# A change to a kernel

A Trainium2 kernel in Tile. Each change is traced through the code before it is run; then its result is given, and at the end why.

## The inputs

From the reference program:

~~~python
D_MODEL = 2048
BATCH = 1
SEQ = 256
DEPTH = 1
D_CONV = D_MODEL // 2
CONV_GROUPS = 16
CONV_WIDTH = 3
D_ATTN = D_MODEL - D_CONV
N_HEADS = 8
HEAD_DIM = D_ATTN // N_HEADS
D_MIX = D_CONV + D_ATTN
D_IN = 4 * D_CONV + 4 * D_ATTN
MOBA_BLOCK = 256
MOBA_TOPK = 3
Q_CHUNK = 64
EPS = 1e-6
CONV_WIDTH_2 = D_MODEL // 2
CONV_KERNEL = 31
SSM_WIDTH = D_MODEL // 2
SSM_GROUP = 16
SSM_GROUPS = SSM_WIDTH // SSM_GROUP
SSM_STATE = 64
N_BRANCHES = 2
IN_WIDTH = 2 * CONV_WIDTH_2 + SSM_WIDTH + N_BRANCHES * D_MODEL
PEER_HEADS = 8
PEER_KEYS = 128
PEER_EXPERTS = PEER_KEYS * PEER_KEYS
PEER_QDIM = 256
PEER_HALF = PEER_QDIM // 2
PEER_TOPK = 16
PEER_TOKEN_BLOCK = 128
RMS_EPS = 1e-6
LN_EPS = 1e-5
DT_MIN = 1e-3
DT_MAX = 1e-1
_drawn_inputs = setup_inputs
def setup_inputs(seed=0):
    out = dict(first_inputs(seed))
    for name, value in second_inputs(seed + 1).items():
        if name != "x":
            out[name + "_2"] = value
    return out
def setup_inputs(seed=0):
    import zlib
    import numpy as np
    out = dict(_drawn_inputs(seed))
    spreads = {}
    factors = {'norm_mix_2': 3.772,
     'b_gate_2': 26.162,
     'conv_b_dw_2': 13.373,
     'conv_ln_g_2': 13.105,
     'conv_ln_b_2': 24.348,
     'ssm_a_re_2': 64.0,
     'ssm_a_im_2': 19.653,
     'ssm_log_dt_2': 20.602,
     'ssm_b_re_2': 31.662,
     'ssm_b_im_2': 31.44,
     'ssm_c_re_2': 32.6,
     'ssm_c_im_2': 30.749,
     'norm_final_2': 20.167,
     'norm_ffn_2': 13.841}
    for name, (base, spread) in spreads.items():
        noise = np.random.default_rng([zlib.crc32(name.encode()), seed]).standard_normal(out[name].shape)
        drawn = base * np.exp(spread * noise) if base else spread * noise
        out[name] = __import__('jax').numpy.asarray(drawn.astype(out[name].dtype))
    for name, factor in factors.items():
        out[name] = (out[name] * factor).astype(out[name].dtype)
    return out
~~~

## The kernel

This version passes the check below. Parts that the changes do not touch are left out, as marked.

~~~python
from contextlib import ExitStack
import numpy as np
import concourse.bass as bass
import concourse.tile as tile
from concourse import mybir
from concourse._compat import with_exitstack
from concourse.masks import make_identity
F32 = mybir.dt.float32
F32R = mybir.dt.float32r
U32 = mybir.dt.uint32
I32 = mybir.dt.int32
AF = mybir.ActivationFunctionType
ALU = mybir.AluOpType
AX = mybir.AxisListType
P = 128
T = 256
D = 2048
KT = 16
NH = 8
EPS = 1e-6
LN_EPS = 1e-5
NEG = -1e30
GROUPS = [(0, 32), (32, 32), (64, 32)]
NS_ = 96
NT = T - NS_
TPS = 2048 // NT
def FV(ap):
    return ap.bitcast(F32)
PCOLS = [
# ... lines 30 to 33 left out
NPAR = sum(n for _, n in PCOLS)
class Weave:
    def __init__(self):
        self.gens = []
        self.free = []
        self.fine = []
        self.paced = []
        self.pace, self.paced_credit = 0.76 * 2350, 0
        self.credit = 0
        self.fine_credit = 0
    def add(self, gen, free=False):
        (self.free if free else self.gens).append(gen)
# ... lines 46 to 65 left out
    def run_paced(self):
        for gen in list(self.paced):
            self.paced_credit = min(self.paced_credit + self.pace, self.pace)
            while self.paced_credit > 0:
                try:
                    cost = next(gen)
                except StopIteration:
                    self.paced.remove(gen)
                    break
                if cost is None:
                    break
                self.paced_credit -= cost
    def run_fine(self, budget):
        self.fine_credit = min(self.fine_credit + budget, budget)
        for gen in list(self.fine):
            while self.fine_credit > 0:
                try:
                    self.fine_credit -= next(gen)
                except StopIteration:
                    self.fine.remove(gen)
                    break
    def drain(self):
        while self.gens or self.free or self.fine:
            self.credit = 0
            self.run_fine(1e9)
            self.run(1e9)
        self.credit = 0
    def finish(self, gen):
        for _ in gen:
            pass
        for q in (self.gens, self.free, self.fine, self.paced):
            if gen in q:
                q.remove(gen)
@with_exitstack
def body(ctx, tc, xT, par, wst, kst, bblk, cblk, gfin, uexp, vexp, out):
    nc = tc.nc
    big = ctx.enter_context(tc.tile_pool(name="big", bufs=1))
    psp = ctx.enter_context(tc.tile_pool(name="psp", bufs=1, space=bass.MemoryType.PSUM))
    drp = ctx.enter_context(tc.tile_pool(name="drp", bufs=1, space=bass.MemoryType.DRAM))
    ctx.enter_context(tc.manual_schedule())
    S = {}
    def slots(ks, dt=F32):
        for k in ks:
            S[k] = big.tile([P, 1024 if k in (24, 25) else 2048], dt, tag=f"s{k}", name=f"s{k}")
        return [S[k] for k in ks]
    B = [psp.tile([P, 512], F32, name=f"b{i}") for i in range(8)]
    prm = big.tile([P, NPAR], F32, name="prm")
    ident = big.tile([P, P], F32, name="ident")
    onesm = big.tile([P, P], F32, name="onesm")
    mask = big.tile([P, P], F32, name="mask")
    small = big.tile([P, 128], F32, name="small")
    col, o = {}, 0
    for nm, n in PCOLS:
        col[nm] = prm[:, o:o + n]
        o += n
    RAW, HI, LO = slots(range(0, 3)), slots(range(3, 6), F32R), slots(range(6, 8), F32R)
    slots([24, 25])
    LDH, LDL = 2, 1
    WU = 192
# ... lines 125 to 130 left out
    EARLY = []
    w_free, w_slot = [], {}
    def raw_of(i):
        return RAW[i % 3] if i < WU else EARLY[i - WU] if i < WU + 3 else S[w_slot[i]]
    def raw_free(i):
        if i < WU:
            return i - 3 < ws["lo"]
        if i < WU + 3:
            return bool(EARLY)
        if i < WU + 6:
            return i - 6 < ws["lo"]
        return bool(w_free)
    def w_release(i):
        k = w_slot.pop(i, None)
        if k is not None:
            w_free.append(k)
    def w_load():
        i = ws["dma"]
        if i >= WU + 3:
            w_slot[i] = i - WU - 3 if i < WU + 6 else w_free.pop(0)
        src, dst_view = order[i]
        nc.sync.dma_start(dst_view(raw_of(i)), src)
        ws["dma"] += 1
    def w_hi():
        i = ws["hi"]
        if i not in whole:
            nc.scalar.activation(hi_of(i), raw_of(i), AF.Copy)
        ws["hi"] += 1
    def w_lo():
        i = ws["lo"]
        if i not in whole:
            nc.vector.tensor_tensor(out=lo_of(i), in0=raw_of(i), in1=FV(hi_of(i)), op=ALU.subtract)
        ws["lo"] += 1
    def w_loads():
        while ws["dma"] < len(order) and raw_free(ws["dma"]):
            w_load()
    def w_ahead(i):
        last = len(order) - 1
        w_loads()
        while ws["lo"] <= min(i + LDL, last) and ws["dma"] > ws["lo"]:
            if ws["hi"] <= ws["lo"]:
                w_hi()
            w_lo()
            w_loads()
        while ws["hi"] <= min(i + LDH, last) and ws["dma"] > ws["hi"]:
            w_hi()
# ... lines 177 to 186 left out
    TMPS = S[24]
    NRING = 4
    free_units = [S[25][:, k * T:(k + 1) * T] for k in range(4)]
    free_pairs = []
    def tmp():
        k = tcur["n"]
        tcur["n"] = (k + 1) % NRING
        return TMPS[:, k * T:(k + 1) * T]
    def hold(n=1):
        return (free_units if n == 1 else free_pairs).pop(0)
    def drop(ap, n=1):
        (free_units if n == 1 else free_pairs).append(ap)
    def step(mm, evac, budget=2600.0, fine=0.0):
        i = ws["n"]
        while pend:
            pend.pop(0)()
        w_ahead(i)
        parts = mm(raw_of(i)) if i in whole else mm(hi_of(i), lo_of(i))
        for _ in parts or ():
            weave.run_fine(fine)
        ws["n"] += 1
        if i in whole:
            w_release(i)
        pend.append(evac)
        weave.run(budget)
        weave.run_paced()
    def flush():
        while pend:
            pend.pop(0)()
    def mm_k(ps, wh, wl, xs, ks, start, stop, woff=0):
        n = len(ks)
        for j, k in enumerate(ks):
            a, b = wh[:, woff + j * P:woff + (j + 1) * P], wl[:, woff + j * P:woff + (j + 1) * P]
            xh, xl = xs(k)
            nc.tensor.matmul(ps, a, xh, start=(start and j == 0), stop=False)
            nc.tensor.matmul(ps, a, xl, start=False, stop=False)
            nc.tensor.matmul(ps, b, xh, start=False, stop=(stop and j == n - 1))
    def mm_perm(ps, wh, wl, xs, perm):
        for j, k in enumerate(perm):
            a, b = wh[:, k * P:(k + 1) * P], wl[:, k * P:(k + 1) * P]
            xh, xl = xs(k)
            nc.tensor.matmul(ps, a, xh, start=(j == 0), stop=False)
            nc.tensor.matmul(ps, a, xl, start=False, stop=False)
            nc.tensor.matmul(ps, b, xh, start=False, stop=(j == len(perm) - 1))
            if j % 4 == 3:
                yield
    def mm_wide(ps, wh, wl, xs2, perm):
        if ps.shape[-1] == T:
            yield from mm_perm(ps, wh, wl, lambda k: (xs2(k)[:, :T], xs2(k)[:, T:]), perm)
            return
        for j, k in enumerate(perm):
            a, b = wh[:, k * P:(k + 1) * P], wl[:, k * P:(k + 1) * P]
            x2 = xs2(k)
            nc.tensor.matmul(ps, a, x2, start=(j == 0), stop=False)
            nc.tensor.matmul(ps[:, :T], b, x2[:, :T], start=False, stop=(j == len(perm) - 1))
            if j % 4 == 3:
                yield
    def total(ps, dst=None):
        if ps.shape[-1] == T:
            return ps
        t = tmp()
        nc.scalar.activation(t, ps[:, T:], AF.Copy)
        dst = t if dst is None else dst
        nc.vector.tensor_tensor(out=dst, in0=ps[:, :T], in1=t, op=ALU.add)
        return dst
    def copy_to(ps, dst):
        if ps.shape[-1] == T:
            nc.scalar.activation(dst, ps, AF.Copy)
        else:
            total(ps, dst)
        return dst
    def hl2(slots):
        def f(k):
            return slots[k // 4][:, (k % 4) * 512:(k % 4 + 1) * 512]
        return f
    def hl_view(slots):
        def f(k):
            s = slots[k // 4]
            o = (k % 4) * 512
            return s[:, o:o + T], s[:, o + T:o + 512]
        return f
    def t_view(slots):
        def f(k):
            return slots[k // 8][:, (k % 8) * T:(k % 8 + 1) * T]
        return f
    def split_to(src, xh, xl):
        nc.scalar.activation(xh, src, AF.Copy)
        nc.vector.tensor_tensor(out=xl, in0=src, in1=FV(xh), op=ALU.subtract)
# ... lines 275 to 278 left out
        nc.vector.tensor_scalar(m, ps, scale, eps, op0=ALU.mult, op1=ALU.add)
# ... lines 280 to 291 left out
    rbuf = big.tile([P, T], F32, name="rbuf")
    NS = [B[6][:, 0:64], B[7][:, 0:64]]
    sqsum = big.tile([P, T], F32, name="sqsum")
    def sum_tokens(sq, start, stop):
        for tt in range(2):
            nc.tensor.matmul(NS[tt], sq[:, tt * P:(tt + 1) * P], onesm[:, 0:64], start=start, stop=stop)
    def need_sqrt():
        nc.scalar.activation(small[:, 127:128], eps_t, AF.Sqrt)
    def norm_rb(fill=None):
        c = small[:, 96:106]
        m, s, r, u = c[:, 0:2], c[:, 2:4], c[:, 4:6], c[:, 6:8]
        V = nc.vector
# ... lines 304 to 319 left out
    def norm_hl(xv, gain, hv, scratch, fill=None):
        V = nc.vector
# ... lines 322 to 361 left out
    xv = t_view(x_s)
# ... lines 363 to 375 left out
    NB = B[7]
# ... lines 377 to 390 left out
    MB = [0]
    banks = [0, 1, 2]
    def mmbank():
        MB[0] = (MB[0] + 1) % len(banks)
        return B[banks[MB[0]]][:, :T]
    def mmbank2(wide=True):
        MB[0] = (MB[0] + 1) % len(banks)
        b = B[banks[MB[0]]]
        return b if wide else b[:, :T]
    AUX = [0]
    def aux():
        AUX[0] = (AUX[0] + 1) % 2
        return B[3 + AUX[0]]
# ... lines 404 to 406 left out
        def f():
            q = copy_to(ps, sl(q_s, j))
            sq = hold()
            nc.scalar.activation(sq, q, AF.Square)
            def g():
                yield None
                for tt in range(2):
                    nc.tensor.matmul(B[5 + tt][:, j * 64:(j + 1) * 64], sq[:, tt * P:(tt + 1) * P], onesm[:, 0:64],
                                     start=True, stop=True)
                drop(sq)
            weave.add(g(), True)
        return f
    def ev_k(ps, j):
        def f():
            k = copy_to(ps, sl(k_s, j))
            sq = hold()
            nc.scalar.activation(sq, k, AF.Square)
            def g():
                yield None
                pk = aux()[:, :T]
                nc.tensor.matmul(pk, onesm, sq, start=True, stop=True)
                drop(sq)
                yield None
                s = tmp()
                nc.scalar.activation(s, pk, AF.Sqrt, scale=1.0 / P, bias=eps_t)
                r = tmp()
                nc.vector.reciprocal(r, s)
                nc.vector.scalar_tensor_tensor(
                    out=sl(k_s, j), in0=sl(k_s, j), scalar=kvec, in1=r, op0=ALU.mult, op1=ALU.mult)
                yield 2200
            weave.add(g(), True)
        return f
    def ev_v(ps, j):
        def f():
            vt = hold()
            copy_to(ps, vt)
            def g():
                yield None
                pv = NB[:, (j % 2) * T:(j % 2 + 1) * T]
                for tt in range(2):
                    nc.tensor.transpose(pv[:, tt * P:(tt + 1) * P], vt[:, tt * P:(tt + 1) * P], ident)
                drop(vt)
                yield None
                nc.scalar.activation(sl(v_s, j), pv, AF.Copy)
            weave.add(g(), True)
        return f
    ATN = B[6]
    def q_scale():
        yield None
        yield None
        t0 = small[:, 24:40]
        for tt in range(2):
            nc.scalar.activation(t0[:, tt * 8:tt * 8 + 8], B[5 + tt].rearrange("p (h c) -> p h c", h=8)[:, :, 0],
                                 AF.Sqrt, scale=1.0 / P, bias=eps_t)
        nc.vector.reciprocal(rq, t0)
        nc.vector.tensor_scalar(rq, rq, P ** -0.5, None, op0=ALU.mult)
# ... lines 463 to 511 left out
    def ev_copy(ps, dst):
        def f():
            copy_to(ps, dst)
        return f
    def ev_c(ps, j):
        def f():
            u = sl(u_s, j)
            nc.vector.tensor_tensor(out=u, in0=total(ps), in1=u, op=ALU.mult)
            def g():
                w = [col["convw"][:, j * 3 + k:j * 3 + k + 1] for k in range(3)]
                t = tmp()
                nc.vector.tensor_scalar(t, u, w[2], None, op0=ALU.mult)
                nc.vector.scalar_tensor_tensor(
                    out=t[:, 1:], in0=u[:, :T - 1], scalar=w[1], in1=t[:, 1:], op0=ALU.mult, op1=ALU.add)
                nc.vector.scalar_tensor_tensor(
                    out=t[:, 2:], in0=u[:, :T - 2], scalar=w[0], in1=t[:, 2:], op0=ALU.mult, op1=ALU.add)
                nc.scalar.activation(u, t, AF.Copy)
                yield 1300
            weave.add(g(), True)
        return f
    SQB = B[6][:, T:512]
    def ev_b(ps, j):
        def f():
            u = sl(u_s, j)
            nc.vector.tensor_tensor(out=u, in0=total(ps), in1=u, op=ALU.mult)
            sq = hold()
            nc.scalar.activation(sq, u, AF.Square)
            def g():
                yield None
                nc.tensor.matmul(SQB, onesm, sq, start=(j == 0), stop=(j == 7))
                drop(sq)
                if j == 7:
                    yield None
                    yield from rstd(SQB, 1.0 / 1024, EPS, rconv)
            weave.add(g(), True)
        return f
    rconv = big.tile([P, T], F32, name="rconv")
    def ev_z(ps, src, gain, r, j, k):
        def f():
            z = tmp()
            nc.scalar.activation(z, total(ps, z), AF.Silu)
            u = sl(src, j)
            nc.vector.scalar_tensor_tensor(
                out=u, in0=u, scalar=gain[:, j:j + 1], in1=r, op0=ALU.mult, op1=ALU.mult)
            nc.vector.tensor_tensor(out=u, in0=u, in1=z, op=ALU.mult)
            split_to(u, *yv(k))
        return f
    decay = big.tile([P, 32], F32, name="decay")
    pi2 = small[:, 63:64]
    cpr3 = [S[23][:, k * 1024:(k + 1) * 1024].rearrange("p (s c) -> p s c", s=32) for k in range(2)]
    tabd = drp.tile([32, P, 2, T], F32, name="tabd")
    nc.gpsimd.memset(pi2, float(np.pi / 2))
    def ssm_params():
        sp = S[15]
        cnt = [0]
        V = nc.vector
        def new(n=32):
            o = cnt[0]
            cnt[0] += n
            return sp[:, o:o + n]
        def ts(out, a, s1, op0, s2=None, op1=None):
            if op1 is None:
                V.tensor_scalar(out, a, s1, None, op0=op0)
            else:
                V.tensor_scalar(out, a, s1, s2, op0=op0, op1=op1)
        def tt(out, a, b, op):
            V.tensor_tensor(out=out, in0=a, in1=b, op=op)
        MAGIC = 12582912.0
        A, M_, SU = ALU.add, ALU.mult, ALU.subtract
# ... lines 581 to 639 left out
        G = nc.gpsimd.tensor_tensor
# ... lines 641 to 697 left out
        ps = mmbank2(1)
# ... lines 699 to 716 left out
    def residual_step(ps, j, xsv, ysv, perm, then=lambda j: None, last=lambda f: f()):
# ... lines 718 to 729 left out
                def f():
                    sum_tokens(sqsum, True, False)
                    sum_tokens(sq, False, True)
                    drop(sq)
# ... lines 734 to 740 left out
        ps = mmbank2(1 and j < KT - 1)
# ... lines 742 to 744 left out
    xd = drp.tile([2, P, 2048], F32, name="xd")
# ... lines 746 to 750 left out
    def bload(ct):
        nc.scalar.dma_start(bexp[ct % 2], bblk[ct])
# ... lines 753 to 761 left out
    WB, YB, LB = B[2:6], B[6], B[7]
    ncre = S[25].rearrange("p (s c) -> p s c", s=32)
    def tload(s):
        nc.scalar.dma_start(tabs[s % 4].rearrange("p (c t) -> p c t", c=2), tabd[s])
    def ssm():
# ... lines 767 to 772 left out
        M_, A, SU = ALU.mult, ALU.add, ALU.subtract
        for it in range(19):
# ... lines 775 to 795 left out
            if it >= 4 and it % 2 == 0:
                ct = (it - 4) // 2
                nc.vector.scalar_tensor_tensor(
                    out=sl(uA, ct), in0=sl(uA, ct), scalar=col["ssmd"][:, ct:ct + 1],
                    in1=YB[:, :T], op0=M_, op1=A)
            if 2 <= it < 16:
                tload(2 * it)
                tload(2 * it + 1)
            if 1 <= it < 17:
# ... lines 805 to 831 left out
                yield 3100
            else:
                yield None
        free_units.extend(units)
    def conv():
        for cp in range(4):
            while conv_ready[0] <= 2 * cp + 1:
                yield None
            cts = (2 * cp, 2 * cp + 1)
            w = lambda ct, k: col["cwdw"][:, ct * 31 + k:ct * 31 + k + 1]
            for ct in cts:
                nc.scalar.activation(sl(acc, ct), sl(glu, ct), AF.Identity, scale=w(ct, 30),
                                     bias=col["cbdw"][:, ct:ct + 1])
            for k in range(29, -1, -1):
                sh = 30 - k
# ... lines 847 to 860 left out
        for ct in range(9):
            if ct < 8:
                a = sl(acc, ct)
                nc.vector.tensor_tensor(out=a, in0=a, in1=mu, op=ALU.subtract)
                while not free_units:
                    yield None
                sq = hold()
# ... lines 868 to 877 left out
        yield from rstd(LB[:, T:], 1.0 / 1024, LN_EPS, rconv)
        cvs.extend(slots([20, 23], F32R))
        cv = hl_view(cvs)
        for ct in range(8):
# ... lines 882 to 885 left out
        for ct in range(8):
            a = sl(acc, ct)
            nc.scalar.activation(a, a, AF.Silu, scale=col["lng"][:, ct:ct + 1], bias=col["lnb"][:, ct:ct + 1])
        yield 0
        yield None
        for ct in range(8):
            nc.scalar.activation(cv(ct)[0], sl(acc, ct), AF.Copy)
            if ct in (3, 7):
                yield 0
# ... lines 895 to 900 left out
    def z_split():
        while ssm_gen in weave.gens:
            yield None
        z_s.extend(slots([19, 22], F32R))
        zv = hl_view(z_s)
        for ct in range(8):
# ... lines 907 to 909 left out
        for ct in range(8):
            nc.scalar.activation(zv(ct)[0], sl(uA, ct), AF.Copy)
            if ct == 3:
                yield 0
# ... lines 914 to 925 left out
    def ev_u(ps, j):
        def f():
            nc.scalar.activation(sl(uA, j), ps, AF.Copy)
            ssm_ready[0] += 1
        return f
    def ev_glu(ps, j):
        def f():
            s = tmp()
            nc.scalar.activation(s, ps, AF.Sigmoid)
            nc.vector.tensor_tensor(out=sl(glu, j), in0=sl(glu, j), in1=s, op=ALU.mult)
            conv_ready[0] += 1
        return f
    def ev_gate(ps, dst, j):
        def f():
            nc.scalar.activation(dst, ps, AF.Sigmoid, bias=col["bgate"][:, j:j + 1])
        return f
    allk = range(KT)
    mix = lambda: 4200.0 if ssm_gen in weave.gens else 3100.0
    proj = lambda ps: lambda wh, wl: mm_perm(ps, wh, wl, hv, allk)
    ps, ps2 = mmbank(), mmbank()
    first_tiles([ps, ps2], hv, [ev_u(ps, 0), ev_u(ps2, 1)])
    for j in range(2, 8):
        ps = mmbank()
        step(proj(ps), ev_u(ps, j), mix())
    for j in range(8):
        ps = mmbank()
        step(proj(ps), ev_copy(ps, sl(glu, j)), mix())
        ps = mmbank()
        step(proj(ps), ev_glu(ps, j), mix())
    for j in range(32):
        ps = mmbank()
        if j == 24:
            weave.finish(ssm_gen)
        step(proj(ps), ev_gate(ps, (g0 if j < 16 else g1)(j % 16), j), mix())
    weave.finish(z_gen)
    flush()
    mv, zv = hl_view(h_s), hl_view(z_s)
    x_s = slots([8, 9])
    xv = t_view(x_s)
    for c in range(2):
        nc.gpsimd.dma_start(x_s[c], xd[c])
    banks[:] = [0, 1, 2, 3]
    def ev_vg(pss, j):
        def f():
            s = tmp()
            nc.scalar.activation(s, pss[1], AF.Sigmoid)
            nc.vector.tensor_tensor(out=s, in0=pss[0], in1=s, op=ALU.mult)
            nc.vector.tensor_tensor(out=g1(j), in0=s, in1=g1(j), op=ALU.mult)
        return f
    def ev_co(pss, j):
        def f():
            for k in range(2):
                e = 2 * j + k
                nc.vector.tensor_tensor(out=g0(e), in0=pss[k], in1=g0(e), op=ALU.mult)
                nc.vector.tensor_tensor(out=g0(e), in0=g0(e), in1=g1(e), op=ALU.add)
                split_to(g0(e), *mv(e))
        return f
    def two(pss, xs):
        def f(wh, wl):
            for k in range(2):
                mm_k(pss[k], wh, wl, xs, range(8), True, True, woff=k * 1024)
        return f
# ... lines 988 to 996 left out
    def split_x(j):
        if not p_s:
            p_s.extend(slots(range(14, 18), F32R))
        xh, xl = hl_view(p_s)(j)
        g = col["gffn"][:, j:j + 1]
        nc.scalar.activation(xh, xv(j), AF.Copy, scale=g)
        nc.vector.scalar_tensor_tensor(out=xl, in0=xv(j), scalar=g, in1=FV(xh), op0=ALU.mult, op1=ALU.subtract)
    weave.drain()
    for j in range(KT):
        ps = mmbank2(1 and j < KT - 1)
        residual_step(ps, j, xv, hl2(h_s), allk, split_x, last_sum.append)
    banks[:] = [0, 1, 2]
    pv = hl_view(p_s)
    allk = range(KT)
    qbuf = []
    rb_s = sqsum
    def ev_pq(ps, j):
        def f():
            q_ready[j] = qbuf[j % 4]
            nc.vector.tensor_tensor(out=q_ready[j], in0=ps, in1=rb_s, op=ALU.mult)
        return f
    q_ready = {}
    ps = mmbank()
    step(lambda wh, wl: mm_perm(ps, wh, wl, pv, allk), ev_pq(ps, 0), 0)
    last_sum.pop(0)()
    slots([11, 12, 13, 18, 19, 20, 21, 22, 23])
    qbuf.extend(S[12][:, k * T:(k + 1) * T] for k in range(4))
    rb = norm_rb()
    nc.scalar.activation(rb_s, rb, AF.Copy)
    xd2 = drp.tile([2, P, 2048], F32, name="xd2")
    xrow = drp.tile([NS_, D], F32, name="xrow")
    hrow = drp.tile([NS_, D], F32, name="hrow")
    ysum = drp.tile([64, D], F32, name="ysum")
    NSP = 6
    STAY = [16, 16, 16, 16]
    assert 16 * NSP + sum(STAY) == NT
    gd = drp.tile([16, P, NSP, 8, 16], F32, name="gd")
    for c in range(2):
        nc.gpsimd.dma_start(xd2[c], x_s[c])
    def transpose(pb, view, dst, q):
        for d in range(4):
            nc.tensor.transpose(pb[:, d * P:(d + 1) * P], view(4 * q + d)[:, 0:P], ident)
        return lambda: nc.scalar.activation(dst[:, q * 512:(q + 1) * 512], pb, AF.Copy)
    n_s = [S[20], S[21]]
    nv = t_view(n_s)
    scor = [S[22], S[23]]
    keys, scr = S[13], S[11]
    nc.sync.dma_start(keys, kst)
    free_pairs.clear()
    ring = [14, 15, 16, 17, 8]
    def act_at(i):
        s = S[ring[i // TPS % len(ring)]]
        return s[:, i % TPS * NT:(i % TPS + 1) * NT]
    iota = big.tile([P, P], F32, name="iota")
    ones_i = scr[:, 0:P].bitcast(I32)
    nc.gpsimd.iota(ones_i, pattern=[[1, P]], base=0, channel_multiplier=0)
    nc.gpsimd.tensor_copy(iota, ones_i)
    def normed():
        for k in range(KT):
            nc.vector.scalar_tensor_tensor(
                out=nv(k), in0=xv(k), scalar=col["gffn"][:, k:k + 1], in1=rb_s, op0=ALU.mult, op1=ALU.mult)
            if k % 4 == 3:
                transpose(B[6 + k // 4 % 2], xv, S[19], k // 4)()
                yield 1900
        EARLY.extend(slots([8, 9, 10]))
        nc.gpsimd.dma_start(xrow, S[19][0:NS_, :])
        w_loads()
        weave.add(tr_gen, True)
    def transposes():
        for q in range(4):
            f = transpose(B[6 + q % 2], nv, S[18], q)
            yield None
            f()
        nc.gpsimd.dma_start(hrow, S[18][0:NS_, :])
        rows(0)
    tr_gen = transposes()
    gT, i1T, i2T, ngT = hold(), hold(), hold(), hold()
    def scores():
        for h in range(NH):
            while len(q_ready) < 2 * h + 2:
                yield None
            pb = B[3 + h % 2]
            for tt in range(2):
                for c in range(2):
                    o = (tt * 2 + c) * P
                    nc.tensor.matmul(pb[:, o:o + P], q_ready[2 * h + c][:, tt * P:(tt + 1) * P],
                                     keys[:, (2 * h + c) * P:(2 * h + c + 1) * P], start=True, stop=True)
            yield None
            for tt in range(2):
                nc.scalar.activation(sl(scor[tt], h), pb[:, tt * T:(tt + 1) * T], AF.Copy)
            s_ready[0] += 1
    s_ready = [0]
    o_ = [0]
    def cut(n):
        o_[0] += n
        return scr[:, o_[0] - n:o_[0]]
# ... lines 1093 to 1103 left out
    def top16(vals, inds, src, work):
        V = nc.vector
        return [
            lambda: V.max(out=vals[:, 0:8], in_=src),
            lambda: V.max_index(out=inds[:, 0:8], in_max=vals[:, 0:8], in_values=src),
            lambda: V.match_replace(out=work, in_to_replace=vals[:, 0:8], in_values=src, imm_value=-3.0e38),
            lambda: V.max(out=vals[:, 8:16], in_=work),
            lambda: V.max_index(out=inds[:, 8:16], in_max=vals[:, 8:16], in_values=work)]
    flat = lambda ap: ap.rearrange("p h k -> p (h k)")
    LCOL = [0, 64, 128]
    ids = mask.bitcast(U32)
    by_part = lambda ap, hs: ap.rearrange("p (q h j) -> p h q j", q=4, h=8)[:, hs]
    parts4 = lambda ap: ap.rearrange("p h (q j) -> p h q j", q=4)
    def number(h):
        hs = slice(h, h + 4)
        nc.vector.scalar_tensor_tensor(out=ab[:, 0, hs], in0=idx[:, 0, hs], scalar=float(P), in1=idx[:, 1, hs],
                                       op0=ALU.mult, op1=ALU.add)
        nc.vector.tensor_copy(by_part(ids, hs), parts4(ab[:, 0, hs]))
    def hand_to(c, g, k0=0, k1=None):
        t0, n = GROUPS[g]
        Q = P // n
        K = P // Q
        k1 = K if k1 is None else k1
        src = abr[:, P:2 * P] if c else ids
        dst = rbuf[:, LCOL[g] + c * K:LCOL[g] + c * K + K]
        dst = dst if c else dst.bitcast(U32)
        for q in range(Q):
            nc.gpsimd.dma_start(dst[n * q:n * q + n, k0:k1], src[t0:t0 + n, K * q + k0:K * q + k1])
    told = set()
    def picks(tt, h):
        V = nc.vector
        hs = slice(h, h + 4)
        V.tensor_copy(ixf[:, hs], ix[:, hs])
        V.tensor_scalar(abu[:, 0, hs], pos[:, hs], 4, None, op0=ALU.logical_shift_right)
# ... lines 1138 to 1150 left out
    def topk():
        V = nc.vector
        for tt in range(2):
# ... lines 1154 to 1193 left out
            if tt == 0:
                V.tensor_copy(by_part(abr[:, P:2 * P], slice(0, 8)), parts4(gat))
                for g in range(len(GROUPS)):
                    hand_to(1, g)
                told.add("gates")
            yield None
            pb = B[5]
            for n, src in enumerate((gat, idx[:, 0], idx[:, 1])):
                nc.tensor.transpose(pb[:, n * P:(n + 1) * P], flat(src), ident)
            yield None
            for n, dst in enumerate((gT, i1T, i2T)):
                nc.scalar.activation(dst[:, tt * P:(tt + 1) * P], pb[:, n * P:(n + 1) * P], AF.Copy)
            nc.scalar.activation(ngT[:, tt * P:(tt + 1) * P], pb[:, 0:P], AF.Copy, scale=-1.0)
            yield None
        weave.fine.append(gb_gen)
    stg = [S[23], S[11]]
    kept = []
    GB = [B[6], B[7]]
    oh = [[S[22][:, (8 * n + k) * P:(8 * n + k + 1) * P] for k in range(8)] for n in range(2)]
    pend_g = []
    def stage(n):
        return stg[n % 2] if n < NSP else kept[n - NSP]
    def by_expert(n):
        return stage(n).rearrange("p (i t) -> p i t", i=P)
    def gbuild():
        retired.update([13, 18])
        free_b[:] = [b for b in free_b if b not in retired]
        kept.extend(slots([9]) + [stg[0], None, None])
        for t4 in range(NT // 4):
            pb = GB[t4 % 2]
            t = NS_ + t4 * 4
            if t4 == 4 * (NSP + 2):
                while retired & set(flying):
                    next(sp_gen)
                kept[2:4] = slots([18, 13])
            nc.vector.tensor_tensor(
                out=S[22][:, (t % 8) * P:(t % 8 + 4) * P].rearrange("p (t j) -> p t j", t=4),
                in0=iota[:, None, :].to_broadcast([P, 4, P]),
                in1=i2T[:, t:t + 4, None].to_broadcast([P, 4, P]), op=ALU.is_equal)
            for q in range(4):
                o, tq = oh[1][(t + q) % 8], slice(t + q, t + q + 1)
                if q < 2:
                    nc.scalar.activation(o, iota, AF.Abs, scale=-1.0, bias=i1T[:, tq])
                    nc.scalar.activation(o, o, AF.Relu, scale=ngT[:, tq], bias=gT[:, tq])
                else:
                    nc.vector.tensor_scalar(o, iota, i1T[:, tq], gT[:, tq], op0=ALU.is_equal, op1=ALU.mult)
            yield 1350
            pend_g.append((t4, pb))
            if len(pend_g) > 1:
                gmm(*pend_g.pop(0))
            if t4 == 4 * NSP + 5:
                gload(0, nc.scalar)
                gload(1, nc.scalar)
        while pend_g:
            gmm(*pend_g.pop(0))
            yield 500
    def gmm(t4, pb):
        n = t4 // 4
        sg = by_expert(n).rearrange("p i t -> p t i")
        for q in range(4):
            t = NS_ + t4 * 4 + q
            nc.tensor.matmul(pb[:, q * P:(q + 1) * P], oh[0][t % 8], oh[1][t % 8], start=True, stop=True)
        nc.scalar.activation(sg[:, (t4 % 4) * 4:(t4 % 4) * 4 + 4, :],
                             pb.rearrange("p (t i) -> p t i", t=4), AF.Copy)
        if t4 % 4 == 3 and n < NSP:
            nc.scalar.dma_start(gd[:, :, n].rearrange("b p i t -> p b i t"),
                                by_expert(n).rearrange("p (b i) t -> p b i t", b=16))
    gblk = lambda b: S[11][:, b % 2 * 1024:b % 2 * 1024 + NSP * P].rearrange("p (n i t) -> p n i t", n=NSP, i=8)
    def gload(b, eng):
        eng.dma_start(gblk(b), gd[b])
    def weigh(i):
        a = act_at(i)
        a3 = a[:, 0:16 * NSP].rearrange("p (n t) -> p n t", n=NSP)
        nc.vector.tensor_tensor(out=a3, in0=a3, in1=gblk(i // 8)[:, :, i % 8, :], op=ALU.mult)
        t0 = 16 * NSP
        for n, w in enumerate(STAY):
            r = a[:, t0:t0 + w]
            nc.vector.tensor_tensor(out=r, in0=r, in1=by_expert(NSP + n)[:, i, :], op=ALU.mult)
            t0 += w
        if i % 8 == 7 and i // 8 + 2 < 16:
            gload(i // 8 + 2, nc.gpsimd)
    x_rep, gaddr = S[19], rbuf.bitcast(U32)
    AHEAD = 4
# ... lines 1277 to 1279 left out
    for j in range(len(batches) + 1):
# ... lines 1281 to 1283 left out
        for kind, m in pair:
            if 0 <= m < len(batches):
                items += [(kind, batches[m][0], batches[m][1] + k) for k in range(4)]
    free_b, flying, retired = [], [], set()
    DCOL = [0, 32, 64]
    n_gathered = [0]
    def gathers():
        while free_b and n_gathered[0] < len(items):
            kind, g, k = items[n_gathered[0]]
            if "all" not in told and not ("first" in told and g == 0 and k < 16):
                return
            b = free_b.pop(0)
            nc.gpsimd.indirect_dma_start(
                out=S[b][:], out_offset=None, in_=uexp if kind == "u" else vexp,
                in_offset=bass.IndirectOffsetOnAxis(ap=gaddr[:, LCOL[g] + k:LCOL[g] + k + 1], axis=0))
            flying.append(b)
            n_gathered[0] += 1
    def rows(g):
        t0, n = GROUPS[g]
        for q in range(P // n):
            nc.gpsimd.dma_start(x_rep[n * q:n * q + n, :], hrow[t0:t0 + n, :])
    def sp_start():
        assert ws["n"] == WU
        slots([6, 5, 7, 18, 3, 4])
        free_b.extend([6, 5, 7, 18])
        w_free.extend([3, 4])
        gathers()
        weave.paced.append(sp_gen)
    def sparse():
        V = nc.vector
# ... lines 1314 to 1317 left out
        V.memset(sel, 0.0)
        V.tensor_reduce(out=sel[:, 64:96], in_=ident.rearrange("p (q t) -> p t q", t=32), axis=AX.X, op=ALU.add)
        late, sums = [], []
        acc_s = None
        for m, (kind, g, k) in enumerate(items):
            t0, n = GROUPS[g]
            while n_gathered[0] <= m or (kind == "v" and "gates" not in told):
                gathers()
                yield None
# ... lines 1327 to 1329 left out
            if kind == "u":
                V.tensor_tensor_reduce(out=buf, in0=buf, in1=x_rep, scale=1.0, scalar=0.0,
                                       op0=ALU.mult, op1=ALU.add, accum_out=dots_[:, k:k + 1])
                if k % 4 == 3:
                    late.append((m + 2, acts[:, k - 3:k + 1], dots_[:, k - 3:k + 1]))
            else:
                a = acts[:, k:k + 1]
                if k % 4 == 0:
                    a4, o = acts[:, k:k + 4], LCOL[g] + n + k
                    V.tensor_tensor(out=a4, in0=a4, in1=rbuf[:, o:o + 4], op=ALU.mult)
                assert k or not chunks
                if g == 0 and k == 0:
                    acc_s = slots([10])[0]
                if k == 0:
                    V.tensor_scalar(acc_s, buf, a, None, op0=ALU.mult)
                else:
                    V.scalar_tensor_tensor(out=acc_s, in0=buf, scalar=a, in1=acc_s, op0=ALU.mult, op1=ALU.add)
            while late and m >= late[0][0]:
                _, dst, src = late.pop(0)
                nc.scalar.activation(dst, src, AF.Gelu_apprx_tanh)
            if b not in retired:
                free_b.append(b)
            if more and s_ready[0] == NH:
                slots(more)
                free_b.extend(more)
                more = []
            gathers()
# ... lines 1357 to 1360 left out
            if sums and m == sums[0][0] and g < 3:
                chunks.extend((sums[0][1], c, acc_s) for c in range(4))
                sums.pop(0)
            if kind == "u" and g == 2 and k == n - 1:
                y, z = slots([15, 16])
                nc.gpsimd.dma_start(y[0:NS_, :], xrow)
                nc.gpsimd.dma_start(z[0:64, :], ysum)
            yield 2350
        y, z = y[0:NS_, :], z[0:NS_, :]
        V.tensor_tensor(out=y[0:64, :], in0=y[0:64, :], in1=z[0:64, :], op=ALU.add)
        yield 1000
        while not u_done[0]:
            yield None
        for c in range(4):
            nc.tensor.matmul(B[c % 2][0:NS_, :], sel, acc_s[:, c * 512:(c + 1) * 512], start=True, stop=True)
            r = y[64:NS_, c * 512:(c + 1) * 512]
            V.tensor_tensor(out=r, in0=r, in1=B[c % 2][64:NS_, :], op=ALU.add)
            if c % 2:
                yield 1000
        while not gf_there[0]:
            yield None
        c = small[0:NS_, 40:50]
        nc.scalar.activation(z, y, AF.Square, accum_out=c[:, 0:1])
        V.tensor_tensor(out=y, in0=y, in1=gf[0:NS_, :], op=ALU.mult)
        yield 2350
        rstd_col(c[:, 0:1], c)
        yield None
        nc.scalar.activation(y, y, AF.Copy, scale=c[:, 3:4])
        nc.gpsimd.dma_start(out[0:NS_, :], y)
    sel, u_done = prm[:, 0:NS_], [False]
    chunks = []
    def join_chunk(b):
        if not chunks:
            return
        g, c, acc_s = chunks.pop(0)
        r = slice(c * 512, (c + 1) * 512)
        nc.tensor.matmul(b[0:32, :], sel[:, 64:96], acc_s[:, r], start=True, stop=True)
        nc.scalar.activation(acc_s[0:32, r], b[0:32, :], AF.Copy)
        if c == 3:
            nc.scalar.dma_start(ysum[32 * g:32 * g + 32, :], acc_s[0:32, :])
    def rstd_col(ssq, c):
        V = nc.vector
        m, s, r, u = [c[:, n:n + 1] for n in range(1, 5)]
        m, r, s, u = m, u, s, r
        V.tensor_scalar(m, ssq, 1.0 / D, EPS, op0=ALU.mult, op1=ALU.add)
        nc.scalar.activation(s, m, AF.Sqrt)
        V.reciprocal(r, s)
        V.tensor_tensor(out=u, in0=r, in1=r, op=ALU.mult)
        V.tensor_tensor(out=u, in0=u, in1=m, op=ALU.mult)
        V.tensor_scalar(u, u, -0.5, 1.5, op0=ALU.mult, op1=ALU.add)
        V.tensor_tensor(out=u, in0=r, in1=u, op=ALU.mult)
# ... lines 1412 to 1422 left out
    assert sorted(steps) == sorted((k, i) for k in "uv" for i in range(P))
    for n, (kind, i) in enumerate(steps):
        order.append((wst[WU + i] if kind == "u" else vexp[i * P:(i + 1) * P, :], plain))
    whole.update(range(WU, WU + 2 * P))
    TOP = 3000.0
    nm_gen = normed()
    weave.gens.insert(0, nm_gen)
    for j in range(1, KT):
        ps = mmbank()
        step(lambda wh, wl: mm_perm(ps, wh, wl, pv, allk), ev_pq(ps, j), TOP)
    sp_start()
    banks[:] = [0, 1]
    MB[0] = 0
    slots([14, 15, 16, 17])
    def u_step(i, budget, fine=0.0):
        ps = B[i % 2][:, :NT]
        def mm(raw):
            for k in range(KT):
                nc.tensor.matmul(ps, raw[:, k * P:(k + 1) * P], nv(k)[:, NS_:T], start=(k == 0), stop=(k == KT - 1))
                if k % 4 == 3:
                    yield
        step(mm, lambda: nc.scalar.activation(act_at(i), ps, AF.Gelu_apprx_tanh), budget, fine)
    acc = [B[2 + d // 3][:, (d % 3) * NT:(d % 3 + 1) * NT] for d in range(KT)]
    def open_sums():
        z = slots([22], F32R)[0][:, 0:512]
        nc.gpsimd.memset(FV(z), 0.0)
        for b in range(6):
            w = NT * min(3, KT - 3 * b)
            nc.tensor.matmul(B[2 + b][:, 0:w], z[:, 0:P], z[:, 0:w], start=True, stop=False)
    def v_products(i, raw, ds):
        for d in ds:
            nc.tensor.matmul(acc[d], raw[:, d * P:(d + 1) * P], act_at(i), start=False,
                             stop=(i == P - 1 and (d % 3 == 2 or d == KT - 1)))
    def v_step(i, budget):
        def mm(raw):
            for d in range(0, KT, 4):
                v_products(i, raw, range(d, d + 4))
                yield
        step(mm, lambda: None, budget)
        n_v[0] += 1
    for i in range(NU0):
        if i == 1:
            weave.finish(tr_gen)
        if i == 4 * TPS:
            slots([8])
        u_step(i, 3300.0, 4200.0 / 4)
    for g in (sc_gen, tk_gen, gb_gen):
        weave.finish(g)
    open_sums()
    slots([22])
    free_b.append(22)
    LAST = 2
    n_weighed = 0
    for kind, i in steps[NU0:-LAST]:
        if kind == "u":
            u_step(i, 0.0)
            if i == P - 1:
                flush()
                u_done[0] = True
                xq = slots([20, 21])
                nc.gpsimd.dma_start(xq[0][:, 0:8 * NT].rearrange("p (d t) -> p d t", d=8),
                                    xd2[0].rearrange("p (d t) -> p d t", d=8)[:, :, NS_:T])
                nc.gpsimd.dma_start(xq[0][:, 8 * NT:9 * NT], xd2[1][:, NS_:T])
                nc.gpsimd.dma_start(xq[1][:, 0:7 * NT].rearrange("p (d t) -> p d t", d=7),
                                    xd2[1].rearrange("p (d t) -> p d t", d=8)[:, 1:8, NS_:T])
            continue
        while n_weighed <= min(i + 2, P - 1):
            weigh(n_weighed)
            n_weighed += 1
        if i == P - 14:
            gf = slots([17])[0]
            nc.gpsimd.dma_start(gf, gfin.to_broadcast([P, D]))
        if i == P - 12:
            need_sqrt()
            gf_there[0] = True
        v_step(i, 0.0)
        join_chunk(B[(NU0 + i + 1) % 2])
    while n_weighed < P:
        weigh(n_weighed)
        n_weighed += 1
    weave.finish(sp_gen)
    flush()
    n0 = ws["n"]
    w_ahead(n0 + LAST - 1)
    ws["n"] += LAST
    zs = slots([9, 23])
    rows_o = slots([10, 19])
    junk = slots([12])[0]
    TB = [B[0], B[1]]
    toks = [(0, P), (P, NT)]
    cols_ = [small[:, 60 + 10 * n:70 + 10 * n] for n in range(2)]
    sq = [small[:, 80 + 10 * n:80 + 10 * n + 6] for n in range(2)]
    jobs = []
    def join(b):
        ds = range(3 * b, min(3 * b + 3, KT))
        z = zs[b // 3][:, (b % 3) * 3 * NT:((b % 3) * 3 + len(ds)) * NT]
        w = len(ds) * NT
        x0 = xq[b // 3][:, (b % 3) * 3 * NT:(b % 3) * 3 * NT + w]
        nc.vector.tensor_tensor(out=z, in0=B[2 + b][:, 0:w], in1=x0, op=ALU.add)
        return ds, z
    def turn(b, ds, z):
        for n, (t0, t1) in enumerate(toks):
            pt = TB[n][0:t1 - t0, 0:len(ds) * P]
            for j in range(len(ds)):
                nc.tensor.transpose(pt[:, j * P:(j + 1) * P], z[:, j * NT + t0:j * NT + t1], ident)
            r = slice(3 * b * P, 3 * b * P + len(ds) * P)
            nc.scalar.activation(junk[0:t1 - t0, r], pt, AF.Square, accum_out=sq[n][0:t1 - t0, b:b + 1])
            nc.vector.tensor_tensor(out=rows_o[n][0:t1 - t0, r], in0=pt, in1=gf[0:t1 - t0, r], op=ALU.mult)
    prev = None
    for b in range(6):
        for i in range(LAST):
            v_products(P - LAST + i, raw_of(n0 + i), range(3 * b, min(3 * b + 3, KT)))
        if prev is not None:
            turn(*prev)
        prev = (b, *join(b))
    turn(*prev)
    for n, (t0, t1) in enumerate(toks):
        c = cols_[n][0:t1 - t0]
        nc.vector.tensor_reduce(out=c[:, 0:1], in_=sq[n][0:t1 - t0, :], axis=AX.X, op=ALU.add)
        rstd_col(c[:, 0:1], c)
        o = rows_o[n][0:t1 - t0, :]
        dst = out[NS_ + t0:NS_ + t1, :]
        nc.scalar.activation(o[:, 0:1024], o[:, 0:1024], AF.Copy, scale=c[:, 3:4])
        nc.sync.dma_start(dst[:, 0:1024], o[:, 0:1024])
        nc.vector.tensor_scalar(o[:, 1024:2048], o[:, 1024:2048], c[:, 3:4], None, op0=ALU.mult)
        nc.sync.dma_start(dst[:, 1024:2048], o[:, 1024:2048])
def wtiles(w):
    k, e = w.shape
    return w.reshape(k // P, P, e // P, P).transpose(2, 1, 0, 3).reshape(e // P, P, k)
def cols(v):
    return v.reshape(-1, P).T
def layout(i):
    f = {k: np.asarray(v) for k, v in i.items()}
    par = {
# ... lines 1557 to 1564 left out
        "ldt": cols(np.repeat(f["ssm_log_dt_2"][0], 64)),
        "ssmd": cols(f["ssm_d_2"][0]), "gffn": cols(f["norm_ffn_2"][0]),
    }
    par = np.concatenate([par[n] for n, _ in PCOLS], axis=1)
# ... lines 1569 to 1591 left out
_INS = ["xT", "par", "wst", "kst", "bblk", "cblk", "gfin", "uexp", "vexp"]
def kernel(**inputs):
# ... lines 1594 to 1598 left out
    for name in _INS:
        a = np.ascontiguousarray(laid[name])
        arrays[f"in_{name}_dram"] = a
        args.append(nc.dram_tensor(f"in_{name}_dram", a.shape, mybir.dt.from_np(a.dtype), kind="ExternalInput").ap())
    args.append(nc.dram_tensor("out_0_dram", (T, D), F32, kind="ExternalOutput").ap())
# ... lines 1604 to 1608 left out
~~~

## The check

Each version is built for the chip and then run in the instruction-level simulator with its race detector on. The run must end, and the outputs must be finite and agree with the reference within bounds. A version can fail by a data race, a semaphore race, a deadlock, NaN or inf, wrong values, a read of memory that it has not written, or a refusal by the build. The simulator fills memory that was never written with NaN and refuses most reads of bytes that still belong to an earlier tile. Tile gives a tile its slot at its first write; tiles of one tag take their slots in the order in which the code first writes them, while other ready work may be reordered; a deadlock over slots is found when the kernel is built.

## Change 1, to the kernel above

~~~diff
--- before.py
+++ after.py
@@ -1027,18 +1027,19 @@
     xrow = drp.tile([NS_, D], F32, name="xrow")
     hrow = drp.tile([NS_, D], F32, name="hrow")
     ysum = drp.tile([64, D], F32, name="ysum")
-    NSP = 6
-    STAY = [16, 16, 16, 16]
+    NSP = 5
+    STAY = [16, 16, 16, 16, 8, 8]
     assert 16 * NSP + sum(STAY) == NT
     gd = drp.tile([16, P, NSP, 8, 16], F32, name="gd")
     for c in range(2):
         nc.gpsimd.dma_start(xd2[c], x_s[c])
     def transpose(pb, view, dst, q):
         for d in range(4):
-            nc.tensor.transpose(pb[:, d * P:(d + 1) * P], view(4 * q + d)[:, 0:P], ident)
-        return lambda: nc.scalar.activation(dst[:, q * 512:(q + 1) * 512], pb, AF.Copy)
+            nc.tensor.transpose(pb[0:NS_, d * P:(d + 1) * P], view(4 * q + d)[:, 0:NS_], ident)
+        return lambda: nc.scalar.activation(dst[0:NS_, q * 512:(q + 1) * 512], pb[0:NS_, :], AF.Copy)
     n_s = [S[20], S[21]]
-    nv = t_view(n_s)
+    nd = lambda k: S[20 + k // 12][:, k % 12 * NT:(k % 12 + 1) * NT]
+    nr = lambda k: S[21][:, 640 + k * NS_:640 + (k + 1) * NS_] if k < 14 else S[12][:, 1024 + (k - 14) * NS_:1024 + (k - 13) * NS_]
     scor = [S[22], S[23]]
     keys, scr = S[13], S[11]
     nc.sync.dma_start(keys, kst)
@@ -1053,8 +1054,10 @@
     nc.gpsimd.tensor_copy(iota, ones_i)
     def normed():
         for k in range(KT):
-            nc.vector.scalar_tensor_tensor(
-                out=nv(k), in0=xv(k), scalar=col["gffn"][:, k:k + 1], in1=rb_s, op0=ALU.mult, op1=ALU.mult)
+            for out_, ts in ((nd(k), slice(NS_, T)), (nr(k), slice(0, NS_))):
+                nc.vector.scalar_tensor_tensor(
+                    out=out_, in0=xv(k)[:, ts], scalar=col["gffn"][:, k:k + 1], in1=rb_s[:, ts],
+                    op0=ALU.mult, op1=ALU.mult)
             if k % 4 == 3:
                 transpose(B[6 + k // 4 % 2], xv, S[19], k // 4)()
                 yield 1900
@@ -1064,7 +1067,7 @@
         weave.add(tr_gen, True)
     def transposes():
         for q in range(4):
-            f = transpose(B[6 + q % 2], nv, S[18], q)
+            f = transpose(B[6 + q % 2], nr, S[18], q)
             yield None
             f()
         nc.gpsimd.dma_start(hrow, S[18][0:NS_, :])
@@ -1216,12 +1219,13 @@
     def by_expert(n):
         return stage(n).rearrange("p (i t) -> p i t", i=P)
     def gbuild():
-        retired.update([13, 18])
-        free_b[:] = [b for b in free_b if b not in retired]
-        kept.extend(slots([9]) + [stg[0], None, None])
+        kept.extend([stg[0]] + slots([9]) + [None, None, S[24], S[21][:, 640:640 + 8 * P]])
         for t4 in range(NT // 4):
             pb = GB[t4 % 2]
             t = NS_ + t4 * 4
+            if t4 == 4 * NSP:
+                retired.update([13, 18])
+                free_b[:] = [b for b in free_b if b not in retired]
             if t4 == 4 * (NSP + 2):
                 while retired & set(flying):
                     next(sp_gen)
@@ -1247,13 +1251,19 @@
         while pend_g:
             gmm(*pend_g.pop(0))
             yield 500
+    def piece(t4):
+        n, t = min(t4 // 4, NSP + 4), t4 * 4
+        if n < NSP + 4:
+            return n, t % 16
+        t -= 16 * n
+        return n + t // 8, t % 8
     def gmm(t4, pb):
-        n = t4 // 4
+        n, t1 = piece(t4)
         sg = by_expert(n).rearrange("p i t -> p t i")
         for q in range(4):
             t = NS_ + t4 * 4 + q
             nc.tensor.matmul(pb[:, q * P:(q + 1) * P], oh[0][t % 8], oh[1][t % 8], start=True, stop=True)
-        nc.scalar.activation(sg[:, (t4 % 4) * 4:(t4 % 4) * 4 + 4, :],
+        nc.scalar.activation(sg[:, t1:t1 + 4, :],
                              pb.rearrange("p (t i) -> p t i", t=4), AF.Copy)
         if t4 % 4 == 3 and n < NSP:
             nc.scalar.dma_start(gd[:, :, n].rearrange("b p i t -> p b i t"),
@@ -1438,7 +1448,7 @@
         ps = B[i % 2][:, :NT]
         def mm(raw):
             for k in range(KT):
-                nc.tensor.matmul(ps, raw[:, k * P:(k + 1) * P], nv(k)[:, NS_:T], start=(k == 0), stop=(k == KT - 1))
+                nc.tensor.matmul(ps, raw[:, k * P:(k + 1) * P], nd(k), start=(k == 0), stop=(k == KT - 1))
                 if k % 4 == 3:
                     yield
         step(mm, lambda: nc.scalar.activation(act_at(i), ps, AF.Gelu_apprx_tanh), budget, fine)
~~~

### Trace

1. The hunks, in order.
 - NSP goes 6 to 5 and STAY becomes six pieces. `gd` shrinks to [16,128,5,8,16].
 - `transpose` handles 96 tokens and writes `pb[0:NS_]` and `dst[0:NS_]`.
 - `nv` is replaced by `nd` (S[20], S[21]) and `nr` (S[21] from column 640, S[12] from 1024).
 - `normed` writes both halves.
 - `transposes` reads `nr`.
 - `gbuild` rebuilds `kept` with S[24] and `S[21][:, 640:1664]`, and delays the retirement of 13 and 18 to t4 = 20.
 - `piece` is new, and `gmm` uses it.
 - `u_step` uses `nd(k)`.

2. Sizes. NT = 256 - 96 = 160. 16·5 + 16·4 + 8·2 = 80 + 80 = 160, so the assert holds. `gblk` takes NSP·P = 640 columns of each 1024-column half of S[11], and `p (n i t)` with i=8 gives t = 640/40 = 16. The load from `gd[b]`, [128,5,8,16], matches.

3. `nd`. For k = 0..11 it takes S[20] columns up to 12·160 = 1920. For k = 12..15 it takes S[21] columns 0..640. `nr` for k = 0..13 takes 640 to 640 + 14·96 = 1984, and k = 14, 15 take S[12] columns 1024 to 1216. `qbuf` covers S[12] columns 0 to 1024. No printed line names S[12] for anything else before `junk`; the `more` of `slots(more)` is left out. Within the printed lines the views are disjoint and in bounds.

4. `normed`: each k writes `nd(k)` from tokens 96..255 and `nr(k)` from tokens 0..95, both on VectorE from SBUF. Every element that `u_step` and `transposes` read later is written here. The read `nd(k)` in `u_step` is 160 wide, matching `ps = B[i % 2][:, :NT]`.

5. `transpose`: the input is [128, 96], the output [96, 128] in PSUM partitions 0..95, and four of them fill one 2 KiB bank. The copy reads `pb[0:NS_, :]`, exactly what was written. The consumers are `xrow` from `S[19][0:NS_, :]` and `hrow` from `S[18][0:NS_, :]`, both 96 rows. Nothing unwritten is read.

6. `piece` by hand.
 - t4 = 0: n = 0, t1 = 0. t4 = 19: n = 4, t1 = 12, and the `gd` store for n = 4 is issued, since 4 < 5.
 - t4 = 20: n = 5, offset 0. t4 = 35: n = 8, offset 12.
 - t4 = 36: n = 9, t = 144 - 144 = 0. t4 = 37: offset 4. t4 = 38: t = 8, n = 10, offset 0. t4 = 39: n = 10, offset 4.
 Stages 9 and 10 are 1024 columns wide, so `p (i t)` with i = 128 gives t = 8. `weigh` ends at column 160 with widths 16, 16, 16, 16, 8, 8. The indexing is right.

7. Does stage 5 collide with stage 4? `stage(4)` is stg[0] = S[23], and `stage(5)` is kept[0], also S[23]. The store of n = 4 is issued inside gmm(19), before gmm(20) writes S[23]. It is the same tile, so Tile's tracked write-after-read makes the copy wait for the store. Only speed is lost there.

8. `kept[2:4] = slots([18, 13])` happens at t4 = 28, while gmm(27) (n = 6) is the one still pending. gmm(28) (n = 7) comes later, so no None is used. Retirement at t4 = 20 precedes it, and `while retired & set(flying)` drains the gathers in flight. `gload(0)` at t4 = 25 follows the n = 4 store issued in trip 20. S[24] is the `tmp` ring: no printed user of `tmp` runs this late (`ev_pq`, the sparse path and `u_step` take none), though `norm_rb`, earlier, is left out.

9. Lifetime of stage 10, which is `S[21][:, 640:640 + 8 * P]` of the tile current when `gbuild` starts. The writes are gmm(38) and gmm(39). The reads are in `weigh(i)` for every i in 0..127, through `by_expert(NSP + n)[:, i, :]`. When is tag s21 handed on? In the final loop, after the up step of the last expert: `if i == P - 1: flush() ... xq = slots([20, 21])`, followed by `nc.gpsimd.dma_start(xq[0]...)` and two DMAs into `xq[1]`.

10. Are the reads of stage 10 over by then? `weigh(127)` multiplies `act_at(127)`, which is written by the evacuation of `u_step(127)`. That evacuation is issued at the earliest by the `flush()` just above `xq = slots([20, 21])`. The calls to `weigh` sit in the "v" branch, reached only after this `continue`, or in the trailing `while n_weighed < P`. So `weigh(127)` is always issued after the new s21 tile and its first writes, and it still reads the old tile through `kept[5]`. Previously s21 held only `nv`, whose last read is `u_step(127)`, so that reallocation was safe; of the other kept slots, 9 and 23 are taken over only after all weighing by `zs = slots([9, 23])`.

11. What does that do? Pool `big` has bufs=1, so `xq[1]` needs the old s21 tile released, and the release depends on all accessors, `weigh(127)` among them. The `xq[1]` DMAs therefore wait for a VectorE multiply that stands later in the program. The body runs under `tc.manual_schedule()`, which keeps each engine's instructions in the order written, and the first write is written before the old tile's last reader.

12. Could the wait simply resolve by letting VectorE go on? `weigh(127)` needs `gblk(15)`, loaded by `gload(15, nc.gpsimd)`, which `weigh(111)` issues. `weigh(111)` runs no earlier than v step 109. The act ring holds 5·12 = 60 tiles, and the first loop contains `if i == 4 * TPS`, i = 48, so it appears to run at least 49 up steps before any v step. With u and v roughly alternating after that, at u step 127 about 80 tiles have been weighed, well short of 112. `gload(15)` would then stand on the gpsimd queue behind the `xq[1]` DMAs. The cycle: the `xq[1]` DMA waits for the old s21 release, which waits for `weigh(127)`, which waits for `gload(15)`, queued behind the `xq[1]` DMA. The definition of `steps` is left out, so the 80 is an estimate. Step 10 does not rest on it: u step 127 precedes `weigh(127)` on any order.

13. Could it appear as overwritten values instead? `xq[1]` fills columns 0..1120 and stage 10 occupies 640..1664, so the bytes overlap. If the slot were handed over anyway, `weigh` would read another tile's bytes. Since the release counts every accessor, the slot stays occupied and the stall comes first.

14. Weighing. Shapes, `piece`, transposes and the S[23] reuse hold. The fault is the lifetime of stage 10: tag s21 is claimed for `xq` while 128-expert weighing still needs the old tile, and its final reader cannot be issued before the claim. The forecast is a slot deadlock, most likely found at the build; a stale-tile read is the less likely form.

Verdict before the run: it deadlocks (chance of passing: 4 in 100).

### Result

The version deadlocked.

~~~text
DeadlockException: Deadlock detected!
Tile s21_16707 (needed by I-16710, InstDMACopy from kernel.py::1496) is waiting for a slot of tag 's21' (without tag= or offset=, a tile's tag is its name) of pool 'big' (bufs=1); all of that tag's slots are held by s21_10163.
If the tiles on a line above must be live at the same time, raise bufs= for their tag or give some of them another tag.
  line 1614, in kernel: with tile.TileContext(nc) as tc:
~~~

## Trying a fix

Steps 9 to 12 find this fault: `s21_16707`, first written by the DMA `I-16710`, is the new `xq[1]`, and the holder `s21_10163` is the tile behind `kept[5]`. The repair tried here claims tag s21 after `weigh(127)` and before the first `join` that reads `xq[1]`; s20 may stay where it is.

~~~diff
--- before.py
+++ after.py
@@ -1490,10 +1490,8 @@
                 flush()
                 u_done[0] = True
-                xq = slots([20, 21])
+                xq = slots([20])
                 nc.gpsimd.dma_start(xq[0][:, 0:8 * NT].rearrange("p (d t) -> p d t", d=8),
                                     xd2[0].rearrange("p (d t) -> p d t", d=8)[:, :, NS_:T])
                 nc.gpsimd.dma_start(xq[0][:, 8 * NT:9 * NT], xd2[1][:, NS_:T])
-                nc.gpsimd.dma_start(xq[1][:, 0:7 * NT].rearrange("p (d t) -> p d t", d=7),
-                                    xd2[1].rearrange("p (d t) -> p d t", d=8)[:, 1:8, NS_:T])
             continue
         while n_weighed <= min(i + 2, P - 1):
@@ -1511,4 +1509,7 @@
         weigh(n_weighed)
         n_weighed += 1
+    xq.extend(slots([21]))
+    nc.gpsimd.dma_start(xq[1][:, 0:7 * NT].rearrange("p (d t) -> p d t", d=7),
+                        xd2[1].rearrange("p (d t) -> p d t", d=8)[:, 1:8, NS_:T])
     weave.finish(sp_gen)
     flush()
~~~

Every `weigh` now stands before the first write of the new s21 tile, so its release waits only for earlier work. The first `join` that reads `xq[1]` is b = 3, after the moved DMA, and 7·160 = 1120 columns still fit. No tile is added. What remains is a second fault hidden so far, such as a left-out user of S[24] or of S[12] past column 1024; nothing printed points to one. Chance of passing: 84 in 100.

The patched version passed the check.

The run confirms that claiming s21 for `xq[1]` after the last `weigh` removes the deadlock, and the check found no second fault; the patched version was not run on a chip. The patch cures the fault for the check and keeps all of change 1.

## Why change 1 failed

The rule that decides the case comes from Tile: with `bufs=1`, a new tile of a tag gets the slot only when the old tile is released, and the release waits for every accessor of the old tile, whichever columns it touches. Under the manual schedule the claim must follow the last of them, unless none of them waits, directly or through other instructions, for the claim or for work queued behind it on its engine. Before the change, s21 held only `nv`, last read by `u_step(127)`, which is issued before the claim.

On a chip. The build stops while the instructions are being ordered, so no program exists and nothing reaches a chip.

The trace in hindsight. The forecast was right, by the true cause. Steps 9 to 12 decided it. One detail is false: step 9 counts two DMAs into `xq[1]`, and steps 11 and 12 repeat the plural, but two of the three copies write `xq[0]` and only the third writes `xq[1]`. The argument needs only that one.

Step 12 rested on the left-out definition of `steps` for its "about 80". The message shows the s21 slot wait, but not the gpsimd-queue link that step 12 adds. Step 8 left `norm_rb` open; the patched version passed with S[24] used as it was. The result settles step 13's alternative: the build stalled on the slot, with no stale bytes read. No second fault was named, and the run of the patched version showed none.

To carry over. When a change parks longer-lived data in spare columns of a single-buffered tile, find where its tag is next claimed, and check that the last reader of every region in the tile is issued before that claim's first write.
